# A change to a kernel

A Trainium2 kernel in raw Bass. Each change is traced through the code before it is run; then its result is given, and at the end why.

## The inputs

From the reference program:

~~~python
D_MODEL = 1024
BATCH = 1
SEQ = 256
DEPTH = 2
GRID_W = 64
CTX_LEN = 256
HEAD_DIM = 64
ROPE_BASE = 10000.0
NORM_EPS = 1e-6
NEG_INF = -1e30
Q_BLOCK = 128
DIFF_HEADS = 4
DIFF_WIDTH = DIFF_HEADS * 2 * HEAD_DIM
NA_HEADS = 8
NA_WIDTH = NA_HEADS * HEAD_DIM
NA_MAX_ROWS = 8
NA_COLS = 16
AB_Q_COLS = DIFF_WIDTH + NA_WIDTH
AB_IN = 3 * DIFF_WIDTH + 3 * NA_WIDTH
AB_OUT = DIFF_WIDTH + NA_WIDTH
GQA_HEADS = 16
GQA_KV_HEADS = 4
GQA_GROUP = GQA_HEADS // GQA_KV_HEADS
SWA_WINDOW = 128
C_Q_COLS = GQA_HEADS * HEAD_DIM
C_KV_COLS = GQA_KV_HEADS * HEAD_DIM
C_IN = C_Q_COLS + 2 * C_KV_COLS
FFN_HIDDEN = (8 * D_MODEL + 3 * 256 - 1) // (3 * 256) * 256
N_EVEN = (DEPTH + 1) // 2
N_ODD = DEPTH // 2
DEPTH_2 = 4
N_MIXERS = 3
MEM_LEN = 256
BLOCK = 128
ROPE_THETA = 10000.0
NEG = -1e30
LN_EPS = 1e-5
RMS_EPS = 1e-6
A_HEADS = 16
A_KV_HEADS = 4
A_HEAD_DIM = 64
A_WINDOW = 128
LRU_WIDTH = D_MODEL
LRU_BLOCKS = 4
LRU_BLOCK_W = LRU_WIDTH // LRU_BLOCKS
LRU_CONV = 4
LRU_C = 8.0
def setup_inputs(seed=0):
    out = dict(first_inputs(seed))
    for name, value in second_inputs(seed + 1).items():
        if name != "x":
            out[name + "_2"] = value
    return out
def setup_inputs(seed=0):
    import zlib
    import numpy as np
    out = dict(_drawn_inputs(seed))
    spreads = {}
    factors = {'norm_g': 8.0,
     'diff_lambda': 8.0,
     'diff_sub_g': 8.0,
     'na_rpb': 8.0,
     'attn_sinks': 8.0,
     'final_g': 5.481,
     'a_sinks_2': 7.629,
     'b_conv_b_2': 8.0,
     'b_b_rgate_2': 38.513,
     'b_b_igate_2': 8.0,
     'c_q_norm_2': 8.0,
     'c_kv_norm_2': 8.0,
     'f_conv_b_2': 8.0}
    for name, (base, spread) in spreads.items():
        noise = np.random.default_rng([zlib.crc32(name.encode()), seed]).standard_normal(out[name].shape)
        drawn = base * np.exp(spread * noise) if base else spread * noise
        out[name] = jnp.asarray(drawn.astype(out[name].dtype))
    for name, factor in factors.items():
        out[name] = (out[name] * factor).astype(out[name].dtype)
    return out
~~~

## The kernel

This version passes the check below. Parts that the changes do not touch are left out, as marked.

~~~python
import math
from contextlib import ExitStack
import numpy as np
import concourse.bass as bass
from concourse import mybir
P = 128
T = 256
D = 1024
KD = D // P
UNIT = 1024
UC = UNIT // KD
RING = 4
# ... lines 13 to 16 left out
EPS_RMS = 1e-6
# ... lines 18 to 50 left out
N_CONSTS = 2048 + 384
# ... lines 52 to 93 left out
UNITS, N_UNITS = unit_bases()
COLS, N_COLS = column_layout()
# ... lines 96 to 102 left out
    def mark(self, semaphore, *event):
        name = self.name_of[id(semaphore)]
        self.count[name] += 1
        self.at[event] = (name, self.count[name])
        return semaphore, 1
    def when(self, *event):
        if event not in self.at:
            if self.final:
                raise KeyError(event)
            return next(iter(self.semaphores.values())), 1
        name, value = self.at[event]
        return self.semaphores[name], value
def write_program(nc, ins, out, ledger):
# ... lines 116 to 120 left out
    mark, when = ledger.mark, ledger.when
    with ExitStack() as ctx:
        def sb(name, cols, dt=fp32):
            return ctx.enter_context(nc.sbuf_tensor(name, [P, cols], dt))
        xt = sb("xt", 8 * 2 * T)
# ... lines 126 to 137 left out
        cols = sb("cols", N_COLS)
        consts = sb("consts", N_CONSTS)
        mods = sb("mods", 2 * 96)
        gains = sb("gains", 2 * 2 * 2 * KD)
        cond = sb("cond_silu", 2 * KD)
        cond4 = sb("cond4", N_COND, fp32r)
        ada_rows = sb("ada_rows", 512)
# ... lines 145 to 150 stand in the diff
        banks = [ctx.enter_context(nc.psum_tensor(f"bank{b}", [P, 512], fp32)) for b in range(8)]
        semaphores = {}
        def sem(name):
            semaphores[name] = ctx.enter_context(nc.semaphore(name))
            return semaphores[name]
        loaded = [sem(f"unit_loaded_{s}") for s in range(RING)]
# ... lines 157 to 163 stand in the diff
        stats_ready = sem("stats_ready")
        rot_ready = sem("rot_ready")
        scores_ready = sem("scores_ready")
        probs_t_ready = sem("probs_t_ready")
        attn_ready = sem("attn_ready")
        gu_ready = sem("gu_ready")
        y_ready = sem("y_ready")
        act_done = sem("act_done")
        dve_done = sem("dve_done")
# ... lines 173 to 182 left out
        def X(k, s, n=T):
            return xt[:, 2 * T * k + T * s:2 * T * k + T * s + n]
# ... lines 185 to 204 left out
        def sq(k):
            return scr[:, T * k:T * (k + 1)]
        def tmp(k):
            return scr[:, 2048 + T * k:2048 + T * (k + 1)]
# ... lines 209 to 244 left out
        def step(q, k, nk, v, outs, scale, masks=None, sink=None, pair=None, needs=()):
# ... lines 246 to 272 left out
        def gqa_steps(width, masks, causal, sinks):
            steps = []
            for n, h in enumerate(ORDER):
# ... lines 276 to 278 left out
                steps.append(step(
# ... lines 280 to 282 left out
                    outs=[(n // 2, 0, off, 64)], scale=S8, masks=masks, sink=sinks + h))
            return steps
        def mla_steps():
            steps = []
            for h in range(8):
                off = 64 * (h % 2)
# ... lines 289 to 294 left out
        def mem_steps():
            steps = []
            for h in range(4):
                steps.append(step(
# ... lines 299 to 301 left out
                    outs=[(2 * h, 0, 0, P), (2 * h + 1, 0, 0, P)], scale=256 ** -0.5))
            return steps
        swa_masks = [const("causal", P, P), const("swa", T)]
# ... lines 305 to 310 stand in the diff
        def conv_index(name):
            return FFNS.index(name) - 3
# ... lines 313 to 319 stand in the diff
                rounds = N_UNITS // RING
                with sp.Fori(1, rounds) as r:
                    for s in range(RING):
                        sp.wait_ge(unit_ready, r * RING + (s + 1 - RING))
                        sp.dma_start(whole(ring, s), stream[bass.ds(r * RING + s, 1), :, :].rearrange("a p n -> p (a n)")
# ... lines 325 to 333 left out
            def _(pe):
                reader = {}
                state = {"owed": 0}
                def claim(b):
                    if b in reader:
                        pe.wait_ge(*when(*reader.pop(b)))
# ... lines 340 to 385 left out
                def project_v(st, u0, n_groups, src, tok_tiles, depth=KD, width=T, units=2):
                    n = 0
                    per = depth // units
                    for j in range(n_groups):
# ... lines 390 to 392 left out
                        for t in range(tok_tiles):
                            b = n % 4
                            claim(b)
                            for k in range(depth):
                                one, mm = product(banks[b][:, 0:width], src(k, t),
                                                  unit(u + k // per, (k % per) * width, width), k == 0, k == depth - 1)
                                release(one)
                            mm.then_inc(*mark(proj_ready, st, "v", n))
                            reader[b] = (st, "vout", n)
                            n += 1
# ... lines 403 to 411 stand in the diff
                            w = unit(u + e, 512 * kk, 512)
                            c4 = cond4[:, 4 * k:4 * k + P]
                            one = pe.matmul(banks[7][:, :], c4, w[0], start=(k == 0), stop=False)
# ... lines 415 to 422 stand in the diff
                        mm = pe.transpose(banks[7][:, 4 * t:4 * t + 4], ada_rows[0:4, P * t:P * (t + 1)],
                                          const("ident", P)[0:4, 0:4])
                    mm.then_inc(*mark(proj_ready, "ada_cols", l, g))
                    reader[7] = ("ada_colsread", l, g)
                def rotate(st, m, src):
                    b = 4 + m % 2
                    claim(b)
                    pe.wait_ge(*when(st, "out", m))
                    pe.matmul(banks[b][:, 0:T], const("swap", P), src, start=True, stop=True
# ... lines 432 to 446 stand in the diff
                        reader[7] = (st, "statsread")
                def stats_behind(st, src, mean=False):
                    def after(m):
                        if m >= 2:
                            stats(st, src, mean=mean, part=[m - 2])
# ... lines 452 to 458 stand in the diff
                        for ev in needs(s):
                            pe.wait_ge(*when(*ev))
                        for i in range(2):
                            b = 2 * (s % 2) + i
                            claim(b)
                            parts = list(zip(d["q"][i], d["k"][i]))
                            for n, (q, k) in enumerate(parts):
                                mm = pe.matmul(banks[b][:, 0:d["nk"][i]], q, k, start=(n == 0),
                                               stop=(n == len(parts) - 1))
                            mm.then_inc(*mark(scores_ready, st, "scores", s, i))
                            reader[b] = (st, "exp", s, i)
                    def transposes(s):
                        d = steps[s]
                        slot = (s - 1 if d["pair"] == 1 else s) % 3
                        for jj in range(0, d["nk"][1] // P, 2):
                            b = 4 + jj // 2
                            claim(b)
                            for i in range(2):
                                pe.wait_ge(*when(st, "probs", s, i))
                                for j in (jj, jj + 1):
                                    if P * j < d["nk"][i]:
                                        mm = pe.transpose(banks[b][:, T * (j % 2) + P * i:T * (j % 2) + P * (i + 1)],
                                                          probs(slot, i)[:, P * j:P * (j + 1)], const("ident", P))
                            mm.then_inc(*mark(probs_t_ready, st, "pt", s, jj // 2))
                            reader[b] = (st, "ptout", s, jj // 2)
                    def values(s):
                        d = steps[s]
                        nj = d["nk"][1] // P
                        for jj in range(0, nj, 2):
# ... lines 488 to 494 stand in the diff
                                mm = pe.matmul(banks[b][off:off + rows, q0:T], d["v"](j, o),
                                               probs_t(done[0] % 2, T * j + q0, T - q0),
                                               start=(j == 0), stop=(j == nj - 1))
                            mm.then_inc(*mark(attn_ready, st, "attn", s, o))
# ... lines 499 to 514 stand in the diff
                    for b in range(6):
                        claim(b)
                    def gate_up(r, t, halves=(0, 1)):
                        if t >= 2:
                            pe.wait_ge(hid_ready, r * BODY + (base + t - 1))
                        for half in halves:
                            u = u0 + 3 * t + half - 1
                            pe.wait_ge(unit_ready, r * (3 * BODY) + (u + 1))
                            for k in range(KD):
                                one, mm = product(banks[4 + t % 2][:, T * half:T * (half + 1)], unit(u, k * P, P),
# ... lines 525 to 528 left out
                    def down(r, t, first=False, last=False):
# ... lines 530 to 534 left out
                        for mo in range(KD):
                            one, mm = product(banks[mo // 2][:, T * (mo % 2):T * (mo % 2) + T], unit(u, P * mo, P),
# ... lines 537 to 542 left out
                    for k in range(KD):
                        pe.wait_ge(*when(*ready(k)))
                        for m in range(3):
                            if k == 0:
                                wait_unit(u0 + m)
                            one, mm = product(banks[4 + m // 2][:, T * (m % 2):T * (m % 2) + T], unit(u0 + m, k * P, P),
# ... lines 549 to 560 left out
                    reader[4] = (name, "zpair", 0)
                    reader[5] = (name, "zpair", 0)
# ... lines 563 to 571 stand in the diff
                project("ab", UNITS["ab"], 16, split(0, 2 * T), 2 * T, ready=lambda k: ("n01", "h", k))
                project_v("ab", UNITS["ab"] + 16, 4, tokens(0, 2 * T), 4)
                for m in ROT0:
                    rotate("ab", m, (Q2 if m < 8 else K2)(m % 8)[:, 0:T])
                def ab_needs(s):
# ... lines 577 to 590 stand in the diff
                    pe.matmul(banks[7][:, :], ones[:, :], scr[:, 512 * n:512 * (n + 1)], start=True, stop=True
                              ).then_inc(*mark(stats_ready, "sub", "stats", n))
                    reader[7] = ("sub", "statsread", n)
                pe.wait_ge(*when("sub", "done", 3))
                pe.wait_ge(*when("at0", "o", len(steps0) - 1, 0))
# ... lines 596 to 617 left out
                for l in range(LAYERS2):
# ... lines 619 to 658 left out
                    else:
# ... lines 660 to 671 left out
                        for n in range(4):
# ... lines 673 to 675 left out
                            for k in range(2):
                                one, mm = product(banks[n][:, :], tokens(0)(4 + k, t), unit(u, 512 * k, 512),
# ... lines 678 to 683 left out
                        needs = lambda s, st=st: [] if s else ([(st + "uq", "rope", 8 + m) for m in range(4)]
# ... lines 685 to 695 left out
                    project(f"x{l}o", UNITS[f"x{l}_out"], 8, split(0), T, after=stats_behind(f"ln{l}1", xin, True))
                    ffn(f"f{l}", split(0), lambda k, l=l: (f"ln{l}1", "x", k))
# ... lines 698 to 705 stand in the diff
                    while fed[0] < min(u + RING, N_UNITS):
                        v = fed[0]
                        act.wait_ge(loaded[v % RING], 16 * (v // RING + 1))
                        if v >= RING:
                            act.wait_ge(unit_used, v - RING + 1)
                        act.activation(whole(ring_high, v), whole(ring, v), ACT.Copy).then_inc(unit_high, 1)
                        fed[0] += 1
# ... lines 713 to 722 left out
                def ada_rows_out(l, g, u):
                    feed(u + 3)
                    act.wait_ge(*when("ada", l, g))
                    act.activation(ada_rows[0:4, :], banks[7][0:4, :], ACT.Copy).then_inc(*mark(act_done, "ada_rows", l, g))
                def ada_cols_out(l, g):
                    act.wait_ge(*when("ada_cols", l, g))
                    if (l, g) != (0, 0):
                        act.wait_ge(*when("mods", *((l, g - 1) if g else (l - 1, 11))))
                    act.activation(ada_cols[:, :], banks[7][:, 0:16], ACT.Copy
                                   ).then_inc(*mark(act_done, "ada_colsread", l, g))
                def squares(st, src, tiles=KD, u0=None):
                    for k in range(tiles):
                        if u0 is not None:
# ... lines 736 to 741 stand in the diff
                def shifted(st, l, part, s):
                    for k in range(KD):
                        act.wait_ge(*when(st, "t", k))
                        act.activation(hi(k, s), tmp(k), ACT.Identity, bias=mod(l, part, k, s)
                                       ).then_inc(*mark(act_done, st, "high", k))
                def affine(st, i):
                    for k in range(KD):
                        act.wait_ge(*when(st, "t", k))
                        act.activation(X(k, 0), tmp(k), ACT.Identity, scale=col("ln_g", KD * i + k),
# ... lines 751 to 757 stand in the diff
                        if s >= 3:
                            t = s - 3 if consumes(steps[s - 3]) else s - 2
                            act.wait_ge(*when(st, "pt", t, (steps[t]["nk"][1] - 1) // 256))
                        act.wait_ge(*when(st, "nb", s))
                        for i in range(2):
                            n = d["nk"][i]
                            act.activation(probs(s % 3, i, n), banks[2 * (s % 2) + i][:, 0:n], ACT.Exp,
                                           bias=sm(NB, 2 * (s % 4) + i), scale=d["scale"],
                                           accum_out=sm(SM, 2 * (s % 4) + i)).then_inc(*mark(act_done, st, "exp", s, i))
                        if d["sink"] is not None:
                            act.activation(sm(ES, 2 * (s % 4), 2), sm(NB, 2 * (s % 4), 2), ACT.Exp,
                                           bias=cols[:, d["sink"]:d["sink"] + 1]).then_inc(*mark(act_done, st, "es", s))
                    def out_t(s):
# ... lines 771 to 773 left out
                        if d["nk"][0] == P:
                            act.activation(probs_t(slot, 0, T), banks[4][:, 0:T], ACT.Copy)
                            act.activation(probs_t(slot, T + P, P), banks[4][:, T + P:2 * T], ACT.Copy
                                           ).then_inc(*mark(act_done, st, "ptout", s, 0))
                        else:
                            for e in range(d["nk"][1] // 256):
                                act.wait_ge(*when(st, "pt", s, e))
# ... lines 781 to 796 stand in the diff
                    assert fed[0] == u0 + RING - 1
                    def tile(r, n):
# ... lines 799 to 820 left out
                    with act.Fori(0, (FT - 2) // BODY) as r:
                        for n in range(2, 2 + BODY):
# ... lines 823 to 829 stand in the diff
                act.activation(small[:, 2:4], small[:, 4:6], ACT.Exp).then_inc(*mark(act_done, "lam_exp"))
                act.wait_ge(*when("lru_abs"))
                act.activation(sm(LRU_NC, 0, 8), sm(LRU_C, 0, 8), ACT.Exp).then_inc(*mark(act_done, "lru_exp"))
                act.wait_ge(*when("lru_exp1"))
                act.activation(sm(LRU_NC, 0, 8), sm(LRU_C, 0, 8), ACT.Ln).then_inc(*mark(act_done, "lru_ln"))
# ... lines 835 to 840 stand in the diff
                            act.wait_ge(*when("n00", "stats"))
                        act.activation(sq(k), X(k, s), ACT.Square).then_inc(*mark(act_done, f"n0{s}", "sq", k))
                    root(f"n0{s}")
                    shifted(f"n0{s}", 0, 0, s)
# ... lines 845 to 851 stand in the diff
                    act.wait_ge(*when("at0", "o", 15, 0))
                    for e in range(2):
                        a = act.activation(scr[:, 512 * n + T * e:512 * n + T * (e + 1)],
                                           Q2(h + e)[:, T * s:T * (s + 1)], ACT.Square)
                    a.then_inc(*mark(act_done, "sub", "sq", n))
# ... lines 857 to 897 left out
                for l in range(LAYERS2):
# ... lines 899 to 935 left out
                    else:
# ... lines 937 to 939 left out
                        for name, m0, tiles in (("cq", 0, 3), ("ckv", 3, 2)):
                            if m0:
                                act.wait_ge(*when(st + "cq", "stats"))
                            for k in range(tiles):
                                act.wait_ge(*when(st + "d", "out", m0 + k))
                                act.activation(sq(k), spare(m0 + k), ACT.Square
                                               ).then_inc(*mark(act_done, st + name, "sq", k))
                            root(st + name)
                            high_of(st + name, "t", lambda k: tmp(m0 + k), tiles=tiles, at=m0 + (1 if m0 else 0))
                        evacuate(st + "uq", 12, Q1, UNITS[st + "_uq"], per_unit=2)
                        evacuate(st + "uk", 8, K1, UNITS[st + "_ukv"], per_unit=4)
                        feed(UNITS[st + "_out"] - 1)
# ... lines 952 to 957 stand in the diff
                            evacuate(f"x{l}q", 8, Q1, UNITS[f"x{l}_q"])
# ... lines 959 to 964 stand in the diff
            def _(dve):
                steps_done = [0]
                def link(ins):
                    steps_done[0] += 1
                    ins.then_inc(dve_step, 1)
                    dve.wait_ge(dve_step, steps_done[0])
                def evacuate_v(st, tiles, dst):
                    for n in range(tiles):
                        dve.wait_ge(*when(st, "v", n))
                        d = dst(n)
                        dve.tensor_copy(d, banks[n % 4][:, 0:d.shape[1]]).then_inc(*mark(dve_done, st, "vout", n))
                def rope(st, m, x, kind):
# ... lines 977 to 979 left out
                    dve.tensor_tensor(s, banks[b][:, 0:T], const("sin" + kind, T), ALU.mult
# ... lines 981 to 998 stand in the diff
                        ledger.at[(st, "statsread")] = ledger.at[(st, "var")]
                    dve.wait_ge(*when(st, "root"))
                    link(dve.reciprocal(rstd[:, 0:T], rstd[:, 0:T]))
                def scaled(st, l, which, s, part):
                    for k in range(KD + 2):
                        if k < KD:
                            dve.scalar_tensor_tensor(out=tmp(k), in0=X(k, s), scalar=gain(l, which, s, k),
                                                     in1=rstd[:, 0:T], op0=ALU.mult, op1=ALU.mult
                                                     ).then_inc(*mark(dve_done, st, "t", k))
                        if k >= 2:
                            j = k - 2
                            dve.wait_ge(*when(st, "high", j))
                            dve.scalar_tensor_tensor(out=lo(j, s), in0=tmp(j), scalar=mod(l, part, j, s),
                                                     in1=hi(j, s).bitcast(fp32), op0=ALU.add, op1=ALU.subtract
                                                     ).then_inc(*mark(dve_done, st, "h", j))
                def low_of(st, event, src, s=0, tiles=KD, at=0):
                    for k in range(tiles):
                        dve.wait_ge(*when(st, "high", k))
# ... lines 1017 to 1031 stand in the diff
                def gated(st, src, l, part, s, tiles, ev):
                    for k in range(tiles):
                        if k < tiles:
                            dve.wait_ge(*when(src, "proj", k))
                        dve.scalar_tensor_tensor(out=X(k, s), in0=banks[k % 4][:, T * s:T * (s + 1)],
                                                 scalar=mod(l, part, k, s), in1=X(k, s), op0=ALU.mult, op1=ALU.add
                                                 ).then_inc(*mark(dve_done, st, "z", k))
# ... lines 1039 to 1045 left out
                def residual(st, src):
                    for k in range(KD):
                        dve.wait_ge(*when(src, "proj", k))
                        dve.scalar_tensor_tensor(out=X(k, 0), in0=X(k, 0), scalar=ALPHA, in1=banks[k % 4][:, 0:T],
                                                 op0=ALU.mult, op1=ALU.add).then_inc(*mark(dve_done, st, "z", k))
                        ledger.at[(src, "out", k)] = ledger.at[(st, "z", k)]
                def residual_ffn(st, name):
                    for k in range(KD):
                        dve.wait_ge(*when(name, "y", k // 2))
                        dve.scalar_tensor_tensor(out=X(k, 0), in0=X(k, 0), scalar=ALPHA,
# ... lines 1056 to 1062 stand in the diff
                        a = 2 * (s % 4)
                        for i in range(2):
                            dve.wait_ge(*when(st, "scores", s, i))
                            b = banks[2 * (s % 2) + i]
                            if d["masks"] is not None:
                                w = d["masks"][i].shape[1]
                                link(dve.tensor_tensor(b[:, 0:w], b[:, 0:w], d["masks"][i], ALU.add))
                            m = dve.tensor_reduce(sm(MX, a + i), b[:, 0:d["nk"][i]], AX.X, ALU.max)
                        link(m)
                        if d["sink"] is None:
                            dve.tensor_scalar(sm(NB, a, 2), sm(MX, a, 2), -d["scale"], None, ALU.mult
                                              ).then_inc(*mark(dve_done, st, "nb", s))
                        else:
                            link(dve.tensor_scalar(sm(MX, a, 2), sm(MX, a, 2), d["scale"],
                                                   cols[:, d["sink"]:d["sink"] + 1], ALU.mult, ALU.max))
                            dve.tensor_scalar(sm(NB, a, 2), sm(MX, a, 2), -1.0, None, ALU.mult
                                              ).then_inc(*mark(dve_done, st, "nb", s))
                    def normalise(s):
# ... lines 1081 to 1093 left out
                        elif d["pair"] == 1:
                            a0 = 2 * ((s - 1) % 4)
                            link(dve.tensor_scalar(sm(RC, a, 2), sm(RC, a, 2), LAM, None, ALU.mult))
                            for i in range(2):
                                p = probs(s % 3, i, d["nk"][i])
                                link(dve.tensor_scalar(p, p, sm(RC, a + i), None, ALU.mult))
                                p0 = probs((s - 1) % 3, i, d["nk"][i])
                                dve.scalar_tensor_tensor(out=p0, in0=p0, scalar=sm(RC, a0 + i), in1=p, op0=ALU.mult,
                                                         op1=ALU.add).then_inc(*mark(dve_done, st, "probs", s, i))
# ... lines 1103 to 1109 stand in the diff
                                                ).then_inc(*mark(dve_done, st, "o", s, o))
                                continue
                            h = hi(tile, stream)[off:off + rows]
                            link(dve.tensor_copy(h, src))
# ... lines 1114 to 1128 stand in the diff
                        b = banks[4 + n % 2]
                        if name[0:3] == "ffn":
# ... lines 1131 to 1161 left out
                def modulations(l, g):
                    dve.wait_ge(*when("ada_colsread", l, g))
                    parts = ada_cols[:, :].rearrange("p (m e s) -> p m e s", e=2, s=2)
                    link(dve.tensor_tensor(sm(88, 0, 8).rearrange("p (m s) -> p m s", s=2), parts[:, :, 0, :],
                                           parts[:, :, 1, :], ALU.add))
                    dst = mods[:, 96 * l + 8 * g:96 * l + 8 * (g + 1)].rearrange("p (m s) -> p m s", s=2)
                    bias = cols[:, COLS["ada_b"] + 48 * l + 4 * g:COLS["ada_b"] + 48 * l + 4 * (g + 1)]
                    dve.tensor_tensor(dst, sm(88, 0, 8).rearrange("p (m s) -> p m s", s=2),
                                      bias.unsqueeze(2).to_broadcast([P, 4, 2]), ALU.add
                                      ).then_inc(*mark(dve_done, "mods", l, g))
                def gains_of(l, which):
                    dve.wait_ge(*when("mods", l, 3 + 6 * which))
                    scale = mods[:, 96 * l + 16 * (1 + 3 * which):96 * l + 16 * (2 + 3 * which)]
                    g = cols[:, COLS["norm_g"] + 8 * (2 * l + which):COLS["norm_g"] + 8 * (2 * l + which + 1)]
                    at = (l * 2 + which) * 2 * KD
                    for s in range(2):
                        i = dve.scalar_tensor_tensor(out=gains[:, at + KD * s:at + KD * (s + 1)],
                                                     in0=scale.rearrange("p (k s) -> p k s", s=2)[:, :, s], scalar=1.0,
# ... lines 1180 to 1187 stand in the diff
                link(dve.tensor_scalar(cond[:, :], cond[:, :], 0.5, None, ALU.mult))
                parts = cond4[:, 0:4 * KD].rearrange("p (k e s) -> p k e s", e=2, s=2)
                whole_cond = cond[:, :].rearrange("p (k s) -> p k s", s=2)
                link(dve.memset(cond4[:, :].bitcast(fp32), 0.0))
# ... lines 1192 to 1210 left out
                dve.tensor_scalar(sm(LRU_C, 0, 8), sm(LRU_NC, 0, 8), 1.0, None, ALU.add
                                  ).then_inc(*mark(dve_done, "lru_exp1"))
                dve.wait_ge(*when("lru_ln"))
                link(dve.tensor_tensor(sm(LRU_C, 0, 8), sm(LRU_NC, 0, 8), sm(80, 0, 8), ALU.add))
                link(dve.tensor_scalar(sm(LRU_NC, 0, 8), sm(LRU_C, 0, 8), 4.0, None, ALU.mult))
                link(dve.tensor_scalar(sm(LRU_C, 0, 8), sm(LRU_C, 0, 8), -4.0, None, ALU.mult))
                link(dve.tensor_scalar(sm(HALF_RB, 0, 8), cols[:, COLS["rgate_b"]:COLS["rgate_b"] + 8], 0.5, None,
# ... lines 1218 to 1240 stand in the diff
                for n in range(4):
                    s, h = n // 2, 2 * (n % 2)
                    dve.wait_ge(*when("sub", "stats", n))
                    dve.tensor_scalar(var[:, :], banks[7][:, :], 1.0 / 128, EPS_RMS, ALU.mult, ALU.add
                                      ).then_inc(*mark(dve_done, "sub", "var", n))
# ... lines 1246 to 1388 left out
ADA_REST = [(0, g) for g in range(4, 12)] + [(1, g) for g in range(12)]
# ... lines 1390 to 1392 left out
def columns_units(w, cols=UC):
# ... lines 1394 to 1410 left out
    ada = [ada_units(x["ada_w"][l]) for l in range(2)]
# ... lines 1412 to 1456 left out
        for i, part in enumerate(parts.get(name, [])):
# ... lines 1458 to 1502 left out
        ins = {n: nc.dram_tensor(f"in_{n}", a.shape, mybir.dt.float32, kind="ExternalInput").ap()
               for n, a in arrays.items()}
# ... lines 1505 to 1509 left out
~~~

## The check

Each version is built for the chip and then run in the instruction-level simulator with its race detector on. The run must end, and the outputs must be finite and agree with the reference within bounds. A version can fail by a data race, a semaphore race, a deadlock, NaN or inf, wrong values, a read of memory that it has not written, or a refusal by the build. The simulator fills memory that was never written with NaN and refuses most reads of bytes that still belong to an earlier tile.

## Change 1, to the kernel above

~~~diff
--- before.py
+++ after.py
@@ -145,6 +145,7 @@
         ada_cols = sb("ada_cols", 16)
         small = sb("small", 96)
         ones = sb("ones", P)
+        mean_of = sb("mean_of", P)
         rstd = sb("rstd", 2 * T)
         mu = sb("mu", T)
         var = sb("var", 2 * T)
@@ -157,7 +158,9 @@
         unit_high = sem("unit_high")
         unit_ready = sem("unit_ready")
         unit_used = sem("unit_used")
-        inputs_loaded = sem("inputs_loaded")
+        columns_loaded = sem("columns_loaded")
+        consts_loaded = sem("consts_loaded")
+        x_loaded = sem("x_loaded")
         bias_loaded = sem("bias_loaded")
         mem_loaded = sem("mem_loaded")
         proj_ready = sem("proj_ready")
@@ -305,6 +308,13 @@
         band_masks = [const("causal", T), const("band1", T)]
         def consumes(st):
             return st["pair"] != 0
+        def out_bank(steps, s, o):
+            if len(steps[s]["outs"]) == 2:
+                return 6 + o
+            return 6 if len(steps) == 32 else 6 + s % 2
+        def ada_fill(i):
+            n, stage = divmod(i, 3)
+            return (n, UNITS["ada0b"] + 4 * n, stage) if n < len(ADA_REST) else None
         FFNS = ["ffn_x0", "ffn_c0", "ffn_x1"] + [f"f{l}" for l in range(LAYERS2)]
         def ffn_base(name):
             return FT * FFNS.index(name)
@@ -313,7 +323,7 @@
         with nc.Block() as block:
             @block.sync
             def _(sp):
-                sp.dma_start(cols[:, :], ins["cols"]).then_inc(inputs_loaded, 16)
+                sp.dma_start(cols[:, :], ins["cols"]).then_inc(columns_loaded, 16)
                 stream = ins["units"]
                 for u in range(RING):
                     sp.dma_start(whole(ring, u), stream[u]).then_inc(loaded[u], 16)
@@ -403,9 +413,10 @@
                         state["owed"] += units
                 def tokens(s, n=T):
                     return lambda k, t: (hi(k, s, n)[:, P * t:P * (t + 1)], lo(k, s, n)[:, P * t:P * (t + 1)])
-                def ada_products(l, g, u):
-                    claim(7)
-                    for e in range(4):
+                def ada_products(l, g, u, part=range(4)):
+                    if 0 in part:
+                        claim(7)
+                    for e in part:
                         wait_unit(u + e)
                         for kk in range(2):
                             k = 2 * e + kk
@@ -415,8 +426,9 @@
                             mm = pe.matmul(banks[7][:, :], c4, w[1], start=False, stop=(k == KD - 1))
                             release(one)
                         state["owed"] += 1
-                    mm.then_inc(*mark(proj_ready, "ada", l, g))
-                    reader[7] = ("ada_rows", l, g)
+                    if 3 in part:
+                        mm.then_inc(*mark(proj_ready, "ada", l, g))
+                        reader[7] = ("ada_rows", l, g)
                 def ada_turn(l, g):
                     pe.wait_ge(*when("ada_rows", l, g))
                     for t in range(4):
@@ -432,15 +444,16 @@
                               ).then_inc(*mark(rot_ready, st, "rot", m))
                     reader[b] = (st, "rotread", m)
                 def stats(st, src, tiles=KD, mean=False, part=None):
+                    weights = (mean_of if mean else ones)[:, :]
                     for k in (range(tiles) if part is None else part):
                         if k == 0:
                             claim(7)
                         if mean:
                             pe.wait_ge(*when(st, "z", k))
-                            pe.matmul(banks[7][:, 0:T], ones[:, :], src(k), start=(k == 0),
+                            pe.matmul(banks[7][:, 0:T], weights, src(k), start=(k == 0),
                                       stop=(k == tiles - 1), skip_group_check=True)
                         pe.wait_ge(*when(st, "sq", k))
-                        mm = pe.matmul(banks[7][:, T:2 * T], ones[:, :], sq(k), start=(k == 0 and not mean),
+                        mm = pe.matmul(banks[7][:, T:2 * T], weights, sq(k), start=(k == 0 and not mean),
                                        stop=(k == tiles - 1), skip_group_check=True)
                     if k == tiles - 1:
                         mm.then_inc(*mark(stats_ready, st, "stats"))
@@ -452,7 +465,7 @@
                         if m == KD - 1:
                             stats(st, src, mean=mean, part=[KD - 2, KD - 1])
                     return after
-                def attention(st, steps, needs, hook=None, tail=None):
+                def attention(st, steps, needs, fill=None):
                     done = [0]
                     def scores(s):
                         d = steps[s]
@@ -488,7 +501,7 @@
                             pe.wait_ge(*when(st, "ptout", s, jj // 2))
                         for o, dst in enumerate(d["outs"]):
                             off, rows = dst[2], dst[3]
-                            b = 6 + o
+                            b = out_bank(steps, s, o)
                             claim(b)
                             for j in range(nj):
                                 q0 = P if P * j >= d["nk"][0] else 0
@@ -499,16 +512,17 @@
                             reader[b] = (st, "o", s, o)
                         done[0] += 1
                     scores(0)
+                    scores(1)
                     for s in range(len(steps)):
-                        if s + 1 < len(steps):
-                            scores(s + 1)
-                        if hook:
-                            hook(s)
+                        if s + 2 < len(steps):
+                            scores(s + 2)
+                        if fill:
+                            fill(2 * s)
                         if consumes(steps[s]):
                             transposes(s)
                             values(s)
-                        if tail:
-                            tail(s)
+                        if fill:
+                            fill(2 * s + 1)
                 def ffn(name, src, ready):
                     u0, base = UNITS[name], ffn_base(name)
                     assert state["owed"] == 1
@@ -563,9 +577,10 @@
                     state["owed"] = 1
                 pe.wait_ge(*when("cond4"))
                 pe.wait_ge(*when("ones"))
-                pe.wait_ge(inputs_loaded, 48)
                 for g in range(4):
                     ada_products(0, g, UNITS["ada0a"] + 4 * g)
+                    if g == 0:
+                        pe.wait_ge(consts_loaded, 16)
                     ada_turn(0, g)
                 for s in range(2):
                     stats(f"n0{s}", lambda k: None)
@@ -577,14 +592,15 @@
                     if s:
                         return []
                     return ([("ab", "rope", m) for m in ROT0] + [("ab", "out", 15), ("ab", "vout", 15)])
-                def ada_rest(s):
-                    if s < len(ADA_REST):
-                        ada_products(*ADA_REST[s], UNITS["ada0b"] + 4 * s)
-                def ada_rest_turn(s):
-                    if s < len(ADA_REST):
-                        ada_turn(*ADA_REST[s])
+                def ada_rest(i):
+                    if ada_fill(i):
+                        n, u, stage = ada_fill(i)
+                        if stage < 2:
+                            ada_products(*ADA_REST[n], u, range(2 * stage, 2 * stage + 2))
+                        else:
+                            ada_turn(*ADA_REST[n])
                 steps0 = diff_steps(0) + diff_steps(1) + na_steps(0) + na_steps(1)
-                attention("at0", steps0, ab_needs, hook=ada_rest, tail=ada_rest_turn)
+                attention("at0", steps0, ab_needs, fill=ada_rest)
                 for n in range(4):
                     claim(7)
                     pe.wait_ge(*when("sub", "sq", n))
@@ -698,8 +714,8 @@
                     stats(f"ln{l}2", xin, mean=True)
             @block.scalar
             def _(act):
-                act.dma_start(consts[:, :], ins["consts"]).then_inc(inputs_loaded, 16)
-                act.dma_start(xt[:, :], ins["x"]).then_inc(inputs_loaded, 16)
+                act.dma_start(consts[:, :], ins["consts"]).then_inc(consts_loaded, 16)
+                act.dma_start(xt[:, :], ins["x"]).then_inc(x_loaded, 16)
                 act.dma_start(nbias[:, :], ins["bias"]).then_inc(bias_loaded, 16)
                 fed = [0]
                 def feed(u):
@@ -736,6 +752,9 @@
                             feed(u0 + k)
                         act.wait_ge(*when(st, "z", k))
                         act.activation(sq(k), src(k), ACT.Square).then_inc(*mark(act_done, st, "sq", k))
+                def mean_square(st):
+                    act.wait_ge(*when(st, "stats"))
+                    act.activation(var[:, T:2 * T], banks[7][:, 0:T], ACT.Square).then_inc(*mark(act_done, st, "mu2"))
                 def root(st, n=T):
                     act.wait_ge(*when(st, "var"))
                     act.activation(rstd[:, 0:n], var[:, 0:n], ACT.Sqrt).then_inc(*mark(act_done, st, "root"))
@@ -751,7 +770,7 @@
                                        bias=col("ln_b", KD * i + k)).then_inc(*mark(act_done, st, "value", k))
                         act.activation(hi(k, 0), tmp(k), ACT.Identity, scale=col("ln_g", KD * i + k),
                                        bias=col("ln_b", KD * i + k)).then_inc(*mark(act_done, st, "high", k))
-                def attention(st, steps, ada=()):
+                def attention(st, steps, ada=False):
                     done = [0]
                     def exps(s):
                         d = steps[s]
@@ -781,16 +800,25 @@
                                 act.activation(probs_t(slot, 512 * e, 512), banks[4 + e][:, :], ACT.Copy
                                                ).then_inc(*mark(act_done, st, "ptout", s, e))
                         done[0] += 1
+                    def ada_rest(i):
+                        if ada_fill(i):
+                            n, u, stage = ada_fill(i)
+                            if stage == 0:
+                                feed(u + 1)
+                            elif stage == 1:
+                                ada_rows_out(*ADA_REST[n], u)
+                            else:
+                                ada_cols_out(*ADA_REST[n])
                     exps(0)
                     for s in range(len(steps)):
-                        if s < len(ada):
-                            ada_rows_out(*ada[s], UNITS["ada0b"] + 4 * s)
+                        if s + 1 < len(steps):
+                            exps(s + 1)
+                        if ada:
+                            ada_rest(2 * s)
                         if consumes(steps[s]):
                             out_t(s)
-                        if s + 1 < len(steps):
-                            exps(s + 1)
-                        if s < len(ada):
-                            ada_cols_out(*ada[s])
+                        if ada:
+                            ada_rest(2 * s + 1)
                 def ffn(name):
                     base = ffn_base(name)
                     u0 = UNITS[name]
@@ -823,7 +851,7 @@
                             tile(r, n)
                     fed[0] = u0 + 3 * FT + 1
                     feed(u0 + 3 * FT - 1)
-                act.wait_ge(inputs_loaded, 48)
+                act.wait_ge(columns_loaded, 16)
                 act.activation(cond[:, :], cols[:, COLS["cond"]:COLS["cond"] + 16], ACT.Tanh, scale=0.5
                                ).then_inc(*mark(act_done, "cond_tanh"))
                 act.wait_ge(*when("lam_dots"))
@@ -835,6 +863,7 @@
                 for g in range(4):
                     ada_rows_out(0, g, UNITS["ada0a"] + 4 * g)
                     ada_cols_out(0, g)
+                act.wait_ge(x_loaded, 16)
                 for s in range(2):
                     for k in range(KD):
                         if s == 1:
@@ -845,7 +874,7 @@
                 evacuate("ab", 16, lambda m: (Q2 if m < 8 else K2)(m % 8), UNITS["ab"])
                 feed(UNITS["ada0b"] - 2)
                 steps0 = diff_steps(0) + diff_steps(1) + na_steps(0) + na_steps(1)
-                attention("at0", steps0, ADA_REST)
+                attention("at0", steps0, ada=True)
                 for n in range(4):
                     s, h = n // 2, 2 * (n % 2)
                     act.wait_ge(*when("at0", "pt", len(steps0) - 1, 0))
@@ -952,6 +981,7 @@
                         attention(st + "t", mla_steps())
                     for i in range(2):
                         squares(f"ln{l}{i}", lambda k: X(k, 0), u0=UNITS[st + "_out" if i == 0 else f"x{l}_out"])
+                        mean_square(f"ln{l}{i}")
                         root(f"ln{l}{i}")
                         affine(f"ln{l}{i}", 3 * l + i)
                         if i == 0:
@@ -959,6 +989,7 @@
                             attention(f"x{l}t", mem_steps())
                     ffn(f"f{l}")
                     squares(f"ln{l}2", lambda k: X(k, 0))
+                    mean_square(f"ln{l}2")
                     root(f"ln{l}2")
                     affine(f"ln{l}2", 3 * l + 2)
             @block.vector
@@ -981,18 +1012,21 @@
                                       ).then_inc(*mark(dve_done, st, "rotread", m))
                     link(dve.tensor_tensor(x, x, const("cos" + kind, T), ALU.mult))
                     dve.tensor_tensor(x, x, s, ALU.add).then_inc(*mark(dve_done, st, "rope", m))
+                def centre(st, k):
+                    dve.tensor_tensor(tmp(k), X(k, 0), mu[:, :], ALU.subtract).then_inc(*mark(dve_done, st, "c", k))
                 def norm(st, dim, eps, mean=False):
                     dve.wait_ge(*when(st, "stats"))
                     b = banks[7]
                     if mean:
-                        link(dve.tensor_scalar(mu[:, :], b[:, 0:T], 1.0 / dim, None, ALU.mult))
-                        link(dve.tensor_tensor(var[:, T:2 * T], mu[:, :], mu[:, :], ALU.mult))
-                        dve.scalar_tensor_tensor(out=var[:, 0:T], in0=b[:, T:2 * T], scalar=1.0 / dim,
-                                                 in1=var[:, T:2 * T], op0=ALU.mult, op1=ALU.subtract
-                                                 ).then_inc(*mark(dve_done, st, "statsread"))
+                        dve.tensor_copy(mu[:, :], b[:, 0:T]).then_inc(*mark(dve_done, st, "mu"))
+                        dve.wait_ge(*when(st, "mu2"))
+                        dve.tensor_tensor(var[:, 0:T], b[:, T:2 * T], var[:, T:2 * T], ALU.subtract
+                                          ).then_inc(*mark(dve_done, st, "statsread"))
                         dve.wait_ge(*when(st, "statsread"))
                         dve.tensor_scalar(var[:, 0:T], var[:, 0:T], 0.0, eps, ALU.max, ALU.add
                                           ).then_inc(*mark(dve_done, st, "var"))
+                        for k in range(2):
+                            centre(st, k)
                     else:
                         dve.tensor_scalar(var[:, 0:T], b[:, T:2 * T], 1.0 / dim, eps, ALU.mult, ALU.add
                                           ).then_inc(*mark(dve_done, st, "var"))
@@ -1017,15 +1051,15 @@
                         dve.tensor_tensor(lo(at + k, s), src(k), hi(at + k, s).bitcast(fp32), ALU.subtract
                                           ).then_inc(*mark(dve_done, st, event, k))
                 def centred(st):
-                    for k in range(KD + 3):
+                    for k in range(KD + 2):
                         if k < KD:
-                            dve.tensor_tensor(tmp(k), X(k, 0), mu[:, :], ALU.subtract).then_inc(*mark(dve_done, st, "c", k))
-                        if 1 <= k <= KD:
-                            dve.wait_ge(*when(st, "c", k - 1))
-                            dve.tensor_tensor(tmp(k - 1), tmp(k - 1), rstd[:, 0:T], ALU.mult
-                                              ).then_inc(*mark(dve_done, st, "t", k - 1))
-                        if k >= 3:
-                            j = k - 3
+                            dve.wait_ge(*when(st, "c", k))
+                            dve.tensor_tensor(tmp(k), tmp(k), rstd[:, 0:T], ALU.mult
+                                              ).then_inc(*mark(dve_done, st, "t", k))
+                        if k + 2 < KD:
+                            centre(st, k + 2)
+                        if k >= 2:
+                            j = k - 2
                             dve.wait_ge(*when(st, "high", j))
                             dve.tensor_tensor(lo(j, 0), X(j, 0), hi(j, 0).bitcast(fp32), ALU.subtract
                                               ).then_inc(*mark(dve_done, st, "x", j))
@@ -1056,7 +1090,7 @@
                                                  in1=banks[k // 2][:, T * (k % 2):T * (k % 2 + 1)],
                                                  op0=ALU.mult, op1=ALU.add).then_inc(*mark(dve_done, st, "z", k))
                         ledger.at[(name, "zpair", k // 2)] = ledger.at[(st, "z", k)]
-                def attention(st, steps, ada=()):
+                def attention(st, steps, ada=False):
                     done = [0]
                     def maxima(s):
                         d = steps[s]
@@ -1103,7 +1137,7 @@
                     def outs(s):
                         d = steps[s]
                         for o, (tile, stream, off, rows) in enumerate(d["outs"]):
-                            src = banks[6 + o][off:off + rows, 0:T]
+                            src = banks[out_bank(steps, s, o)][off:off + rows, 0:T]
                             dve.wait_ge(*when(st, "attn", s, o))
                             if d["pair"] == 1:
                                 dve.tensor_copy(Q2(tile)[:, T * stream:T * (stream + 1)], src
@@ -1114,15 +1148,17 @@
                             dve.tensor_tensor(lo(tile, stream)[off:off + rows], src, h.bitcast(fp32), ALU.subtract
                                               ).then_inc(*mark(dve_done, st, "o", s, o))
                     maxima(0)
+                    maxima(1)
                     for s in range(len(steps) + 1):
                         if s < len(steps):
                             normalise(s)
+                        if s + 2 < len(steps):
+                            maxima(s + 2)
                         if s >= 1 and consumes(steps[s - 1]):
                             outs(s - 1)
-                        if s + 1 < len(steps):
-                            maxima(s + 1)
-                        if s < len(ada):
-                            modulations(*ada[s])
+                        for i in (2 * s - 2, 2 * s - 1):
+                            if ada and i >= 0 and ada_fill(i) and ada_fill(i)[2] == 2:
+                                modulations(*ADA_REST[ada_fill(i)[0]])
                 def ffn(name):
                     base = ffn_base(name)
                     def tile(r, n):
@@ -1180,8 +1216,9 @@
                                                      in1=g, op0=ALU.add, op1=ALU.mult)
                     link(i)
                 link(dve.memset(ones[:, :], 1.0))
+                link(dve.memset(mean_of[:, :], 1.0 / D))
                 ledger.at[("ones",)] = ("dve_step", steps_done[0])
-                dve.wait_ge(inputs_loaded, 48)
+                dve.wait_ge(columns_loaded, 16)
                 dve.wait_ge(*when("cond_tanh"))
                 link(dve.scalar_tensor_tensor(out=cond[:, :], in0=cond[:, :], scalar=1.0,
                                               in1=cols[:, COLS["cond"]:COLS["cond"] + 16], op0=ALU.add, op1=ALU.mult))
@@ -1218,23 +1255,25 @@
                                        ALU.mult))
                 link(dve.tensor_scalar(sm(HALF_IB, 0, 8), cols[:, COLS["igate_b"]:COLS["igate_b"] + 8], 0.5, None,
                                        ALU.mult))
+                for g in range(4):
+                    modulations(0, g)
+                gains_of(0, 0)
+                dve.wait_ge(x_loaded, 16)
+                for s in range(2):
+                    norm(f"n0{s}", D, EPS_RMS)
+                    scaled(f"n0{s}", 0, 0, s, 0)
                 dve.wait_ge(bias_loaded, 16)
+                dve.wait_ge(consts_loaded, 16)
                 for h in range(8):
                     b = nbias[:, 384 * h:384 * (h + 1)]
                     i = dve.scalar_tensor_tensor(out=b, in0=b, scalar=float(HD ** 0.5), in1=const("na", 384),
                                                  op0=ALU.mult, op1=ALU.add)
                 link(i)
-                for g in range(4):
-                    modulations(0, g)
-                gains_of(0, 0)
-                for s in range(2):
-                    norm(f"n0{s}", D, EPS_RMS)
-                    scaled(f"n0{s}", 0, 0, s, 0)
                 evacuate_v("ab", 16, lambda n: V(n % 4, 256 * (n // 4), 256 * (n // 4) + 256))
                 for m in ROT0:
                     rope("ab", m, (Q2 if m < 8 else K2)(m % 8)[:, 0:T], "_ax")
                 steps0 = diff_steps(0) + diff_steps(1) + na_steps(0) + na_steps(1)
-                attention("at0", steps0, ADA_REST)
+                attention("at0", steps0, ada=True)
                 gains_of(0, 1)
                 gains_of(1, 0)
                 gains_of(1, 1)
~~~

### Trace

1. Hunks, in order.
   - New SBUF `mean_of` (128 fp32 columns, 512 bytes a partition).
   - `inputs_loaded` splits into `columns_loaded`, `consts_loaded` and `x_loaded`.
   - `out_bank` and `ada_fill` are new.
   - `ada_products` takes a part.
   - `stats` uses `mean_of` for mean norms.
   - PE attention looks two steps ahead and runs `fill` twice a step.
   - ACT: `mean_square` on bank 7; `exps(s + 1)` moves before `out_t(s)`.
   - DVE: new `norm` and `centred`; `maxima` two ahead; `modulations` by stage.
   - The nbias scaling moves after the n0 norms.

2. Loads. Could an engine read before its load?
   - The PE's first `ada_products` reads `cond4` and ring units. `ident` enters in `ada_turn`, after `pe.wait_ge(consts_loaded, 16)`.
   - ACT reads `cols` after `columns_loaded`, and X after `act.wait_ge(x_loaded, 16)`.
   - DVE waits for `columns_loaded` before cond, `x_loaded` before `scaled`, and both bias and consts before the nbias loop. `rope` comes later still.
   - Lines 1192 to 1210 are left out. The PE no longer waits for x, but its n0 `stats` reads `sq`, which ACT writes after x.
   - Each semaphore has one DMA and is waited for at its full 16, as the Trainium skill demands of a DMA completion.

3. `mean_of` is written by a linked memset before `ledger.at[("ones",)]` takes `steps_done[0]`, so `pe.wait_ge(*when("ones"))` covers both constants. 1/1024 is exact in fp32. bank 7 then holds the mean and the mean square, so dropping `1.0 / dim` in DVE is consistent.

4. Output banks. at0 has 8 + 8 + 16 = 32 steps (4 heads in pairs, two streams; 8 NA heads, two streams), agreeing with `when("at0", "o", 15, 0)` for the diff half. `out_bank` returns 6 throughout, leaving 7 to ada. GQA (16) and MLA (8) alternate 6 and 7; memory steps use 6 + o. PE and DVE call the same function, and `claim(b)` waits for `(st, "o", s, o)`.

5. Score lookahead. `scores(2)` claims banks 0 and 1 and waits for `exp 0`; `scores(s+2)` waits for `exp s`, which ACT issues in trip s-1. DVE trip s issues `maxima(s+2)` after `normalise(s)`; ACT's `exps(s+1)` needs `nb(s+1)`, from DVE trip s-1. DVE's `outs(s-1)` needs `values(s-1)`, PE trip s-1, which claims bank 6 on `o(s-2)`, DVE trip s-1. None of these edges goes to a later trip, so there is likely no cycle. At the end `scores(31)` is issued in trip 29 and DVE trip 32 does only `outs(31)`.

6. Could probs be overwritten early? `exps(3)` reuses slot 0. Step 0 is not consumed, so t = 1 and it waits for `pt 1`, PE trip 1; ACT issues it in trip 2. `exps(5)` waits for `pt 3`, PE trip 3, and is issued in ACT trip 4. NB and MX have four slots: `maxima(s+2)` reuses those of step s-2, whose ACT reads come before `exp s`, awaited by `normalise(s)` (part of it left out). No overwrite.

7. ada stages. `len(ADA_REST)` is 20, so i runs to 59; 32 steps give i to 63.
   - n=0: i=0 units u and u+1, i=1 units u+2 and u+3, i=2 turn.
   - n=1: i=3, 4, 5. n=19: i=57, 58, 59, in trips 28 and 29.
   - The group in bank 7 stays open between parts, but only ada uses 7 during at0.
   - DVE serves i=2 in trip 2 and i=5 in trip 3. `ada_cols_out` at i=5 (ACT trip 2) waits for the mods of i=2, DVE trip 2, whose needs are `scores(4)` and `attn 1`, both already issuable. That closes.

8. Could the ring starve? `feed(x)` converts up to v = x+3 and waits for `unit_used` ≥ x. `feed(UNITS["ada0b"] - 2)` leaves u and u+1 ready, enough for stage 0. `feed(u + 1)` needs used ≥ u+1, which the first product of e=1 gives by releasing u. It converts to u+4, so stage 1 has u+2 and u+3. `feed(u + 3)` needs used ≥ u+3, which the first product of e=3 gives by releasing u+2. The next group finds three units (to u+6). `release` and `wait_unit` are in left-out lines; this follows the `owed` lines shown.

9. Mean norm. ACT writes `var[:, T:2 * T]`, and DVE's subtract waits for `mu2`. `centre` reads `mu` after the wait on `statsread`, a later count of the same `dve_done`, so the copy has completed. tmp(0) and tmp(1) are scr 2048 to 2560, apart from `sq` (0 to 2047); earlier ACT readers precede `mu2`. In `centred`, `t k` follows `c k`; ACT overwrites X(k) only after `t k`. Trip k=9 handles j=7.

10. New neighbours on bank 7: ACT runs `act.activation(var[:, T:2 * T], banks[7][:, 0:T], ACT.Square)` and DVE `dve.tensor_copy(mu[:, :], b[:, 0:T])`, each waiting only for `stats`. Does anything order the two? No line does. Both are reads, so no value depends on their order. The Trainium skill's PSUM page says that two engines on one bank and quadrant collide on hardware, reads with reads included. DVE's second read of the bank waits for `mu2`, and the PE's next write claims `statsread`, after both. The open exposure is therefore read against read alone, harmless to bytes in a memory-race sense but forbidden on the chip.

11. Operands: ACT reads fp32 PSUM and writes SBUF, and the DVE subtract has one PSUM input (`b`) and one SBUF input, both legal. 512 bytes of growth is small; the total cannot be formed.

12. Weighing. Loads, lookahead, ada stages and ring counts close. The one fault candidate is the unordered read pair in step 10, which would be B if the detector counts two reads of one PSUM bank. As no write is involved, the likelier forecast is that the version passes. The riskiest new access is ACT's square of bank 7; `dve.wait_ge(*when(st, "mu2"))` orders it before the subtract and the next PE claim, but not against the copy.

Verdict before the run: it passes the check (chance of passing: 60 in 100).

### Result

The version failed with a data race.

~~~text
PsumBankConflict: PSUM bank conflict (core 0): Activation READ(bank7) and the earlier DVE READ(bank7) both use PSUM bank 7, partitions 0-31, and nothing orders them: the earlier instruction is DVE instruction #1272 and engine Activation is only synchronized with DVE instructions through #1271.
Prior Instruction I-19729 : DVE TensorCopy wait:S[stats_ready]>=13 out=[dt.float32@mu_set:[[256, 128], [1, 256]]] in=[dt.float32@bank7_set:[[512, 128], [1, 256]]]  update:S[dve_done]++1
Current Instruction I-15098 : ACT Activation wait:S[stats_ready]>=13 out=[dt.float32@var_set+256:[[512, 128], [1, 256]]] in=[dt.float32@bank7_set:[[512, 128], [1, 256]], 0, 1, 0] func=ActivationFunctionType.Square  update:S[act_done]++1
~~~

## Trying a fix

Step 10 found this pair: DVE #1272, the TensorCopy into `mu`, and the ACT Square, both waiting only for `stats_ready` 13 on bank 7, while ACT is synchronized through #1271. The Square has to wait for `(st, "mu")`, which DVE already marks and which itself follows `stats`.

~~~diff
--- before.py
+++ after.py
@@ -754,5 +754,5 @@
                         act.activation(sq(k), src(k), ACT.Square).then_inc(*mark(act_done, st, "sq", k))
                 def mean_square(st):
-                    act.wait_ge(*when(st, "stats"))
+                    act.wait_ge(*when(st, "mu"))
                     act.activation(var[:, T:2 * T], banks[7][:, 0:T], ACT.Square).then_inc(*mark(act_done, st, "mu2"))
                 def root(st, n=T):
~~~

The copy of bank 7 completes before `mu` counts, so the Square follows it, and `mu2` still orders the Square before the subtract. DVE needs nothing from ACT between `stats` and `mu`, so no cycle arises, and every mean norm uses this one helper. No space is added. The remaining risk is a later fault that this stop hid, in the alternating banks 6 and 7 or the two-step lookahead of later attentions, where some lines are left out. Chance of passing: 82 in 100.

The patched version passed the check.

The run confirms that the `(st, "mu")` wait clears the conflict, and no later fault showed; the patched version was not run on a chip. The patch cures the fault. It gives up the overlap of DVE's copy with ACT's Square, and no hunk is proven alone. "The Square has to wait for `(st, "mu")`" is too strong: the Square could keep its wait for `stats` and the copy could wait for `mu2`, which orders the two reads the other way round.

## Why change 1 failed

The deciding rule is that of the Trainium skill's PSUM page: two engines may not use one bank and quadrant at once, reads against reads included. Before the change DVE alone read the statistics of a mean norm from bank 7, and it squared `mu` from SBUF with `link`, so no second reader needed an order.

A chip would be exposed too: by that page, overlapping reads raise `PSUM_COLLISION` and mostly return wrong data. Whether these two would overlap there was not run.

The trace in hindsight. Step 10 found the exact pair and saw that "No line does" order them, then called it "harmless to bytes in a memory-race sense". The page cited in that step says that colliding readers mostly get wrong data, so "no value depends on their order" does not hold on the chip, where unordered reads may overlap.

Step 12 made the verdict hang on whether the detector counts two reads, and assumed that it does not. The printed `norm` and `mean_square`, with that page, sufficed to forecast the failure.

The patched version keeps the new loads, lookahead, ada stages and ring use, and it passed, which agrees with the closings of steps 2 and 5 to 8 without proving each of them.

To carry over. When a change gives a second engine its own read of a PSUM bank, look for a wait that orders it against the other engine's read of that bank and quadrant, because two reads collide as well.
